# A change to a kernel

A Trainium2 kernel in raw Bass. Each change is traced through the code before it is run; then its result is given, and at the end why.

## The inputs

From the reference program:

~~~python
D_MODEL = 1024
BATCH = 1
SEQ = 256
DEPTH = 2
N_MIXERS = 2
DIFF_HEAD_DIM = 64
DIFF_HEADS = D_MODEL // (2 * DIFF_HEAD_DIM)
MOBA_HEAD_DIM = 64
MOBA_HEADS = D_MODEL // MOBA_HEAD_DIM
MOBA_BLOCK = 256
MOBA_TOPK = 3
Q_BLOCK = 128
MOBA_Q_CHUNK = 16
D_FF = 2816
N_EXPERTS = 8
TOP_K_EXPERTS = 2
D_EXPERT = 3584
NORM_EPS = 1e-6
SUBLN_EPS = 1e-5
N_DIFF_LAYERS = (DEPTH + 1) // 2
N_MOBA_LAYERS = DEPTH // 2
kernel_name = 'hybrid_diffattn_moba_moe_trunk'
_drawn_inputs = setup_inputs
def setup_inputs(seed: int = 0) -> dict:
    key = jax.random.key(seed)
    ks = jax.random.split(key, 18)
    D = D_MODEL
    nrm = jax.random.normal
    return {
        'x': nrm(ks[0], (BATCH, SEQ, D), jnp.float32),
        'norm_mix': 1.0 + 0.02 * nrm(ks[1], (DEPTH, D), jnp.float32),
        'norm_ffn': 1.0 + 0.02 * nrm(ks[2], (DEPTH, D), jnp.float32),
        'diff_w_qkv': nrm(ks[3], (N_DIFF_LAYERS, D, 3 * D), jnp.float32) * D ** -0.5,
        'diff_w_o': nrm(ks[4], (N_DIFF_LAYERS, D, D), jnp.float32) * D ** -0.5,
        'diff_lambda': 0.1 * nrm(ks[5], (N_DIFF_LAYERS, 4, DIFF_HEAD_DIM), jnp.float32),
        'diff_subln': 1.0 + 0.02 * nrm(ks[6], (N_DIFF_LAYERS, 2 * DIFF_HEAD_DIM), jnp.float32),
        'moba_w_qkv': nrm(ks[7], (N_MOBA_LAYERS, D, 3 * D), jnp.float32) * D ** -0.5,
        'moba_w_o': nrm(ks[8], (N_MOBA_LAYERS, D, D), jnp.float32) * D ** -0.5,
        'ffn_w_gate': nrm(ks[9], (N_DIFF_LAYERS, D, D_FF), jnp.float32) * D ** -0.5,
        'ffn_w_up': nrm(ks[10], (N_DIFF_LAYERS, D, D_FF), jnp.float32) * D ** -0.5,
        'ffn_w_down': nrm(ks[11], (N_DIFF_LAYERS, D_FF, D), jnp.float32) * D_FF ** -0.5,
        'moe_router': nrm(ks[12], (N_MOBA_LAYERS, D, N_EXPERTS), jnp.float32) * D ** -0.5,
        'moe_w_gate': nrm(ks[13], (N_MOBA_LAYERS, N_EXPERTS, D, D_EXPERT), jnp.float32) * D ** -0.5,
        'moe_w_up': nrm(ks[14], (N_MOBA_LAYERS, N_EXPERTS, D, D_EXPERT), jnp.float32) * D ** -0.5,
        'moe_w_down': nrm(ks[15], (N_MOBA_LAYERS, N_EXPERTS, D_EXPERT, D), jnp.float32) * D_EXPERT ** -0.5,
        'final_norm': 1.0 + 0.02 * nrm(ks[16], (D,), jnp.float32),
    }
def setup_inputs(seed=0):
    import zlib
    import numpy as np
    out = dict(_drawn_inputs(seed))
    spreads = {}
    factors = {}
    for name, (base, spread) in spreads.items():
        noise = np.random.default_rng([zlib.crc32(name.encode()), seed]).standard_normal(out[name].shape)
        drawn = base * np.exp(spread * noise) if base else spread * noise
        out[name] = __import__('jax').numpy.asarray(drawn.astype(out[name].dtype))
    for name, factor in factors.items():
        out[name] = (out[name] * factor).astype(out[name].dtype)
    return out
~~~

## The kernel

This version passes the check below. Parts that the changes do not touch are left out, as marked.

~~~python
import math
from contextlib import ExitStack
import numpy as np
import concourse.bass as bass
from concourse import mybir
F32 = mybir.dt.float32
F32R = mybir.dt.float32r
I32 = mybir.dt.int32
U32 = mybir.dt.uint32
ALU = mybir.AluOpType
ACT = mybir.ActivationFunctionType
AX = mybir.AxisListType
P = 128
GROUP = 512
RING = 7
HL = 6
AHEAD = 5
GS = 8
SLOT = GS * GROUP
POOL_EVERY = 4
POOL_GS = GS // POOL_EVERY
BIG = 1e30
def trunk(nc, x, norm_mix, norm_ffn, diff_w_qkv, diff_w_o, diff_lambda, diff_subln, moba_w_qkv, moba_w_o,
          ffn_w_gate, ffn_w_up, ffn_w_down, moe_router, moe_w_gate, moe_w_up, moe_w_down, final_norm, out):
    _, T, D = x.shape
    TB = T // P
    KD = D // P
    FF = ffn_w_gate.shape[2]
    E, DE = moe_w_gate.shape[1], moe_w_gate.shape[3]
    W = 512
    NF = -(-FF // W)
    NE = DE // W
    FBW = W // P
    PAIRS = D // P
    UNITS = PAIRS * TB
    EPS, SUB_EPS, SUB = 1e-6, 1e-5, 1.0 - (0.8 - 0.6 * math.exp(0.0))
    LAM_INIT = 0.8 - 0.6 * math.exp(0.0)
    SCALE = 64 ** -0.5
# ... lines 39 to 41 left out
    slots = []
    def cols(w, k, c, n):
        return w[0].rearrange("(k p) n -> p k n", p=P)[:, :, c:c + n]
    def rows(w, r, n):
        return w[0][r:r + n, :].rearrange("(g p) n -> p g n", p=P)
    first_slot = {}
    for layer, (wqkv, wo) in enumerate(((diff_w_qkv, diff_w_o), (moba_w_qkv, moba_w_o))):
# ... lines 49 to 67 left out
    NS = len(slots)
    first_group = [sum(g for _, g in slots[:s]) for s in range(NS + 1)]
    NG = first_group[NS]
    STEPS = UNITS + 2
    FILL = ([5, 3, 4, 3, 3, 3, 3, 3, 3, 2, 0, 0, 0, 1, 1, 1, 0, 0], [5, 3, 4, 3, 3, 3, 3, 3, 3, 2, 0, 0, 0, 1, 1, 1, 1, 1])
    LATE = 2
    HALF_BUILD = 12
    filled = [[first_group[first_slot["qkv", layer] + 2] + sum(FILL[layer][:t]) for t in range(STEPS + 1)]
              for layer in range(2)]
    ends = [[[s for s in range(first_slot["qkv", layer] + 2, first_slot["wo", layer])
              if filled[layer][t] < first_group[s + 1] <= filled[layer][t + 1]] for t in range(STEPS)]
            for layer in range(2)]
    assert all(filled[layer][11] == first_group[first_slot["wo", layer]] for layer in range(2))
    group_of = [(s, g) for s in range(NS) for g in range(slots[s][1])]
    by_pool = [g % POOL_EVERY == POOL_EVERY - 1 for _, g in group_of]
    pool_upto = [sum(by_pool[:n]) for n in range(NG + 1)]
    dve_upto = [n - pool_upto[n] for n in range(NG + 1)]
    item_slots = [("gate", 0), ("up", 0)]
    for c in range(1, NE):
        item_slots += [("gate", c), ("up", c), ("down", c - 1)]
    item_slots += [("down", NE - 1)]
    item_slot = {key: j for j, key in enumerate(item_slots)}
    IS = len(item_slots)
    IG = GS * IS
    LAST_TURN = GS * item_slot["down", NE - 2] + 4
    assert IS % RING == 0 and IG % HL == 0 and all(g == GS for _, g in slots[-RING:])
    with ExitStack() as ctx:
        def sb(name, shape, dt=F32, stack=ctx):
            return stack.enter_context(nc.sbuf_tensor(name, shape, dt))
        def sem(name):
            return ctx.enter_context(nc.semaphore(name))
        ring = sb("ring", [P, RING, SLOT])
        whi = sb("whi", [P, HL, GROUP], F32R)
        wlo = sb("wlo", [P, HL, GROUP], F32R)
        xhi = sb("xhi", [P, KD, T], F32R)
        xlo = sb("xlo", [P, KD, T], F32R)
        res = sb("res", [P, TB, D])
# ... lines 105 to 109 left out
        before = sb("before", [P, P])
# ... lines 111 to 138 left out
        hhi = sb("hhi", [P, FBW, T], F32R)
        hlo = sb("hlo", [P, FBW, T], F32R)
        ihi = sb("ihi", [P, KD, P], F32R)
        ilo = sb("ilo", [P, KD, P], F32R)
# ... lines 143 to 178 left out
        psA = ctx.enter_context(nc.psum_tensor("psA", [P, 2, W], F32))
        psB = ctx.enter_context(nc.psum_tensor("psB", [P, 2, W], F32))
        psY = ctx.enter_context(nc.psum_tensor("psY", [P, 4, W], F32))
# ... lines 182 to 186 left out
        first_half = sem("first_half")
        slot_full = [sem(f"slot_full{r}") for r in range(RING)]
        hi_done = sem("hi_done")
        lo_dve = sem("lo_dve")
        lo_pool = sem("lo_pool")
        group_used = sem("group_used")
        consts = sem("consts")
        gains_T = sem("gains_T")
# ... lines 195 to 252 left out
        def repeat(ap, dim, n):
            layout = [list(d) for d in ap.ap]
            return bass.AP(ap.tensor, ap.offset, layout[:dim] + [[0, n]] + layout[dim:])
        def row_part(t, tb, half):
            return t[:, :, :].rearrange("p k t -> p (k t)")[:, tb * D + half * W:tb * D + (half + 1) * W]
        def place_of(c):
            return slice(c % 2 * P, c % 2 * P + P)
        def flat(t, w):
            return t[:, :, :].rearrange("p b n -> p (b n)")[:, 0:w * TB]
        def hid_parts(c):
            if c % 2 == 0:
                return hhi, hlo
            return [t[:, :, :].rearrange("p (b a) n -> p b (a n)", a=2) for t in (ihi, ilo)]
        def f(ap):
            return ap.bitcast(F32)
        def ring_group(s, g):
            return ring[:, s % RING, g * GROUP:(g + 1) * GROUP]
        def wait_group(eng, n):
            if by_pool[n]:
                eng.wait_ge(lo_pool, pool_upto[n + 1])
            else:
                eng.wait_ge(lo_dve, dve_upto[n + 1])
        def n_items(eng):
            eng.wait_ge(table_set, 1)
            return eng.value_load(extra[0:1, 0:1], min_val=0, max_val=3) + E
        def slot_landed(i, j):
            r = (NS + j) % RING
            dense = sum(1 for s in range(NS) if s % RING == r)
            return i * (16 * IS // RING) + 16 * (dense + j // RING + 1)
        def used_at(i, m):
            return i * IG + (NG + m)
        def wait_item_group(eng, i, m):
            pool_m, rest = divmod(m, POOL_EVERY)
            if rest == POOL_EVERY - 1:
                eng.wait_ge(lo_pool, i * (IG // POOL_EVERY) + (pool_upto[NG] + pool_m + 1))
            else:
                eng.wait_ge(lo_dve, i * (IG - IG // POOL_EVERY) + (dve_upto[NG] + m - pool_m + 1))
        BUILDS = [("norm", 0), ("attn", 0), ("norm", 1), ("norm", 2), ("attn", 1), ("norm", 3)]
        ROWS_BEFORE = [0, 2, 4, 6, None, 8]
        GAIN_ROW = (0, 2 * KD, KD, 3 * KD)
        PARTS = [(half, tb) for half in range(2) for tb in range(TB)]
        ROWS_GAINED = 11
        def turned(b, q):
            if BUILDS[b][0] == "norm":
                return psY[:, q, :]
            return psA[:, q, :] if q < 2 else psY[:, q - 2, :]
        @block.sync
        def _(sp):
            for tb in range(TB):
                sp.dma_start(res[:, tb, :], x[0, tb * P:(tb + 1) * P, :]).then_inc(x_in[tb], 16)
            sp.dma_start(gain_rows[0:2 * KD, :], norm_mix.rearrange("l (k p) -> (l k) p", p=P)).then_inc(gains_in, 16)
            sp.dma_start(gain_rows[2 * KD:4 * KD, :], norm_ffn.rearrange("l (k p) -> (l k) p", p=P)).then_inc(gains_in, 16)
            sp.dma_start(gain_rows[4 * KD:4 * KD + 1, :], diff_subln[:, :]).then_inc(gains_in, 16)
            for s, (src, groups) in enumerate(slots):
                if s == 2:
                    sp.dma_start(lam, diff_lambda[0].partition_broadcast(P)).then_inc(lam_in, 16)
                    sp.dma_start(rt[:, :, :], moe_router[0].rearrange("(k p) e -> p k e", p=P)).then_inc(router_in, 16)
                if s >= RING:
                    n = first_group[s - RING + 1]
                    sp.wait_ge(lo_dve, dve_upto[n])
                    sp.wait_ge(lo_pool, pool_upto[n])
                dst = ring[:, s % RING, 0:groups * GROUP].rearrange("p (k n) -> p k n", n=src.shape[2])
                if s == 0:
                    sp.dma_start(dst[:, 0:KD // 2, :], src[:, 0:KD // 2, :]).then_inc(first_half, 16)
                    dst, src = dst[:, KD // 2:, :], src[:, KD // 2:, :]
                sp.dma_start(dst, src).then_inc(slot_full[s % RING], 16)
            dve_past = sp.alloc_register("dve_past")
            pool_past = sp.alloc_register("pool_past")
            sp.reg_mov(dve_past, dve_upto[NG] + (GS - POOL_GS) * (1 - RING))
            sp.reg_mov(pool_past, pool_upto[NG] + POOL_GS * (1 - RING))
            def load(r, dst, src):
                sp.wait_ge(lo_dve, dve_past)
                sp.wait_ge(lo_pool, pool_past)
                sp.dma_start(dst, src).then_inc(slot_full[r], 16)
                sp.reg_add(dve_past, dve_past, GS - POOL_GS)
                sp.reg_add(pool_past, pool_past, POOL_GS)
            def item(e):
                for j, (kind, c) in enumerate(item_slots):
                    r = (NS + j) % RING
                    if kind == "down":
                        src = moe_w_down[0][e, c * W:(c + 1) * W, :].rearrange("(g p) n -> p g n", p=P)
                    else:
                        w = moe_w_gate if kind == "gate" else moe_w_up
                        src = w[0][e, :, c * W:(c + 1) * W].rearrange("(k p) n -> p k n", p=P)
                    load(r, ring[:, r, :].rearrange("p (k n) -> p k n", n=src.shape[2]), src)
            with sp.Fori(0, E) as i:
                item(i)
            n = n_items(sp)
            with sp.If(n > E):
                with sp.Fori(E, n) as i:
                    e = sp.value_load(extra[0:1, bass.ds(i - (E - 1), 1)], min_val=0, max_val=E - 1)
                    item(e)
            r = NS % RING
            load(r, ring[:, r, 0:2], moe_w_down[0][0, 0:P, 0:2])
            for tb in range(TB):
                sp.wait_ge(out_rows, tb + 1)
                sp.dma_start(out[0, tb * P:(tb + 1) * P, :], rowbuf[:, tb, :]).then_inc(stored, 16)
            sp.wait_ge(stored, 16 * TB)
        @block.scalar
        def _(act):
            split = [0]
            def split_to(n):
                for m in range(split[0], min(n, NG)):
                    s, g = group_of[m]
                    if m == 0:
                        act.wait_ge(first_half, 16)
                    elif g == (0 if s else GS // 2):
                        act.wait_ge(slot_full[s % RING], 16 * (s // RING + 1))
                    if m >= HL:
                        act.wait_ge(group_used, m - HL + 1)
                    nc.scalar.copy(whi[:, m % HL, :], ring_group(s, g)).then_inc(hi_done, 1)
                split[0] = max(split[0], min(n, NG))
            def square_sums(norm):
                for part, (half, tb) in enumerate(PARTS):
                    if norm == 0:
                        act.wait_ge(x_in[tb], 16)
                    elif norm < 4:
                        act.wait_ge(res_done, 4 * (norm - 1) + part + 1)
                    else:
                        act.wait_ge(add_done, n * TB + (part + 1))
                    cs = slice(half * W, (half + 1) * W)
                    nc.scalar.activation(rowbuf[:, tb, cs], res[:, tb, cs], ACT.Square, scale=D ** -0.5,
                                         accum_out=ssq[:, norm, half, tb:tb + 1]).then_inc(ssq_done, 1)
            def build(b, first=0, last=KD // 2):
                kind, j = BUILDS[b]
                for q in range(first, last):
# ... lines 379 to 402 left out
            def copy_probT(layer, u):
                n = UNITS * layer + u
                blocks = (u % TB + 1) * (1 if layer == 0 else 2)
                act.wait_ge(probT_done, n + 1)
                if u >= 2:
                    act.wait_ge(pv_done, n - 1)
                nc.scalar.copy(probsT[:, u % 2, 0:blocks, :], psY[:, 2, 0:blocks * P]).then_inc(probT_out, 1)
            def head_square(u):
                pair, tb = u // TB, u % TB
                at = tb * (PAIRS // 2) + pair % (PAIRS // 2)
                act.wait_ge(o_done, u + 1)
                if u >= 1:
                    act.wait_ge(o_ssq, u)
                nc.scalar.activation(junk[:, :], rowbuf[:, tb, pair * P:(pair + 1) * P], ACT.Square,
                                     accum_out=head_ssq[:, pair // (PAIRS // 2), at:at + 1]).then_inc(o_ssq, 1)
# ... lines 418 to 433 left out
            for layer in range(2):
# ... lines 435 to 467 left out
                if layer == 0:
                    build(2)
                    for c in range(NF):
                        w = width[c]
                        split_to(first_group[gate_slot[c] + 1] + AHEAD)
                        act.wait_ge(group_used, first_group[gate_slot[c] + 1])
                        if c:
                            act.wait_ge(hlo_done, c)
# ... lines 476 to 480 left out
                        if c >= 2:
                            act.wait_ge(group_used, first_group[down_slot[c - 2] + 1])
                        nc.scalar.copy(flat(hid_parts(c)[0], w), flat(hidT, w)).then_inc(hhi_done, 1)
                    split_to(first_group[first_slot["qkv", 1]] + AHEAD)
            act.wait_ge(router_in, 16)
            nc.scalar.copy(rt_hi[:, :, :], rt[:, :, :]).then_inc(rt_split, 1)
            nc.scalar.copy(ident_r[:, :], ident[:, :])
            nc.scalar.copy(count[:, 0, :], ones[:, :])
            nc.scalar.copy(count[:, 1, :], before[:, :]).then_inc(count_set, 1)
            build(5)
            for half in range(2):
# ... lines 492 to 496 left out
                for tb in range(TB):
                    nc.scalar.copy(row_part(xhi, tb, half), rowbuf[:, tb, half * W:(half + 1) * W]).then_inc(rowhi_done, 1)
            def item_split(i, first, last):
                for m in range(first, last):
                    j, g = m // GS, m % GS
                    r = (NS + j) % RING
                    if g == 0:
                        act.wait_ge(slot_full[r], slot_landed(i, j))
                    act.wait_ge(group_used, used_at(i, m - HL + 1))
                    nc.scalar.copy(whi[:, (NG + m) % HL, :], ring[:, r, g * GROUP:(g + 1) * GROUP]).then_inc(hi_done, 1)
            def gather_hi(i, q):
                act.wait_ge(gather_mm, 2 * i + (q + 1))
                nc.scalar.copy(ihi[:, 4 * q:4 * q + 4, :], psY[:, 2 + q, :]).then_inc(ihi_done, 1)
            def hidden_hi(i, c):
                act.wait_ge(m_hidT, i * NE + (c + 1))
                nc.scalar.copy(hhi[:, :, place_of(c)], psB[:, 1, :].rearrange("p (b t) -> p b t", t=P)).then_inc(m_hhi, 1)
            nc.scalar.activation(small[:, 8:9], ones[:, 0:1], ACT.Silu)
            item_split(0, 0, AHEAD)
            gather_hi(0, 0)
            n = n_items(act)
            with act.Fori(0, n) as i:
                done = AHEAD
                for c in range(NE):
# ... lines 520 to 526 left out
                    if c:
                        hidden_hi(i, c - 1)
                    act.wait_ge(group_used, used_at(i, stop - AHEAD))
                    nc.scalar.activation(hid, psA[:, 0, :], ACT.Silu).then_inc(m_silu, 1)
                stop = LAST_TURN + AHEAD
# ... lines 532 to 544 left out
        def _(pool):
            links = [0]
            def link(ins):
                links[0] += 1
                ins.then_inc(chain_pool, 1)
                pool.wait_ge(chain_pool, links[0])
            def select(ap, fill, op, base, pattern, per_row):
                return nc.gpsimd.affine_select(out=ap, in_=ap, compare_op=op, fill=fill, base=base,
                                               pattern=pattern, channel_multiplier=per_row)
# ... lines 554 to 566 left out
                                allow_small_or_imprecise_dtypes=True))
            link(select(dist[:, 0:P], BIG, ALU.is_ge, 0, [[-1, P]], 1))
            select(dist[:, P:3 * P], BIG, ALU.is_ge, P, [[-1, T]], 1).then_inc(consts, 1)
            halved = [0]
            def halve_to(n):
                for m in range(halved[0], min(n, NG)):
                    if by_pool[m]:
                        s, g = group_of[m]
                        pool.wait_ge(hi_done, m + 1)
                        nc.gpsimd.tensor_tensor(wlo[:, m % HL, :], ring_group(s, g), f(whi[:, m % HL, :]),
                                                ALU.subtract).then_inc(lo_pool, 1)
                halved[0] = max(halved[0], min(n, NG))
            def root(norm):
                for tb in range(TB):
                    at = rstd[:, norm, tb:tb + 1]
                    pool.wait_ge(ssq_done, 4 * norm + PARTS.index((0, tb)) + 1)
                    link(nc.gpsimd.tensor_scalar(at, ssq[:, norm, 0, tb:tb + 1], EPS, None, ALU.add))
                    pool.wait_ge(ssq_done, 4 * norm + PARTS.index((1, tb)) + 1)
                    link(nc.gpsimd.tensor_tensor(at, at, ssq[:, norm, 1, tb:tb + 1], ALU.add))
                    nc.gpsimd.tensor_tensor(at, at, halfneg[:, 0:1], ALU.pow).then_inc(rstd_done, 1)
            root(0)
            for half in range(2):
                if half == 0:
                    halve_to(filled[0][UNITS // 2 + 2] + AHEAD)
                else:
                    halve_to(first_group[first_slot["wo", 0] + 1])
                pool.wait_ge(o_ssq, (half + 1) * UNITS // 2)
                at = head_rstd[:, half, :]
                link(nc.gpsimd.tensor_scalar(at, head_ssq[:, half, :], 1.0 / P, SUB_EPS, ALU.mult, ALU.add))
                nc.gpsimd.tensor_tensor(at, at, halfneg[:, 0:PAIRS], ALU.pow).then_inc(o_rstd, 1)
            halve_to(first_group[first_slot["ffn", 0]] + HL)
            root(1)
            halve_to(first_group[first_slot["qkv", 1]] + HL)
            root(2)
            halve_to(NG)
            root(3)
            nc.gpsimd.memset(f(pickT[:, :]), 0.0)
            nc.gpsimd.memset(f(yhi[:, :]), 0.0)
            nc.gpsimd.memset(f(ylo[:, :]), 0.0).then_inc(ylo_done, 2)
            for part, (half, tb) in enumerate(PARTS):
                pool.wait_ge(rowhi_done, part + 1)
                nc.gpsimd.tensor_tensor(row_part(xlo, tb, half), rowbuf[:, tb, half * W:(half + 1) * W],
                                        f(row_part(xhi, tb, half)), ALU.subtract).then_inc(rowlo_done, 1)
            n = n_items(pool)
            with pool.Fori(0, n) as i:
                for m in range(POOL_EVERY - 1, IG, POOL_EVERY):
                    j, g = m // GS, m % GS
                    pool.wait_ge(hi_done, used_at(i, m + 1))
                    nc.gpsimd.tensor_tensor(wlo[:, (NG + m) % HL, :], ring[:, (NS + j) % RING, g * GROUP:(g + 1) * GROUP],
                                            f(whi[:, (NG + m) % HL, :]), ALU.subtract).then_inc(lo_pool, 1)
            root(4)
        @block.vector
        def _(dve):
            links = [0]
            def link(ins):
                links[0] += 1
                ins.then_inc(chain_dve, 1)
                dve.wait_ge(chain_dve, links[0])
            halved = [0]
            def halve_to(n):
                for m in range(halved[0], min(n, NG)):
                    if not by_pool[m]:
                        s, g = group_of[m]
                        dve.wait_ge(hi_done, m + 1)
                        nc.vector.tensor_tensor(wlo[:, m % HL, :], ring_group(s, g), f(whi[:, m % HL, :]),
                                                ALU.subtract).then_inc(lo_dve, 1)
                halved[0] = max(halved[0], min(n, NG))
            def norm_diag(norm):
                for tb in range(TB):
                    dve.wait_ge(rstd_done, TB * norm + tb + 1)
                    nc.vector.tensor_scalar(rowbuf[:, tb, 0:P], ident[:, :], rstd[:, norm, tb:tb + 1], None,
                                            ALU.mult).then_inc(rows_done, 1)
            def build(b, first=0, last=KD // 2):
                kind, j = BUILDS[b]
                for q in range(first, last):
# ... lines 642 to 670 left out
            def combine(u):
                keys = (u % TB + 1) * P
                dve.wait_ge(exp_done, u + 1)
                link(nc.vector.reciprocal(prob_inv[:, 0, u, :], prob_sum[:, 0, u, :]))
                link(nc.vector.tensor_scalar(mix[:, u:u + 1], prob_sum[:, 0, u, 0:1], prob_inv[:, 0, u, 1:2],
                                             small[:, 4:5], ALU.mult, ALU.mult))
                nc.vector.scalar_tensor_tensor(
                    out=probs[:, u % 2, 0, 0:keys], in0=probs[:, u % 2, 1, 0:keys], scalar=mix[:, u:u + 1],
                    in1=probs[:, u % 2, 0, 0:keys], op0=ALU.mult, op1=ALU.add).then_inc(mixed, 1)
            def invert(u):
                dve.wait_ge(exp_done, UNITS + u + 1)
                nc.vector.reciprocal(prob_inv[:, 1, u, :], prob_sum[:, 1, u, :]).then_inc(mixed, 1)
# ... lines 683 to 694 left out
            def norm_heads(half):
                dve.wait_ge(o_rstd, half + 1)
                for tb in range(TB):
                    rows_ = rowbuf[:, tb, half * W:(half + 1) * W].rearrange("p (h d) -> p h d", d=P)
                    factor = head_rstd[:, half, tb * (PAIRS // 2):(tb + 1) * (PAIRS // 2)]
                    ins = nc.vector.tensor_tensor(rows_, rows_, repeat(factor, 2, P), ALU.mult)
                ins.then_inc(rows_done, 1)
            def update_residual(end, bank):
                halve_to(end + AHEAD - 1)
                for half in range(2):
                    dve.wait_ge(group_used, end - 1 + half)
                    for tb in range(TB):
                        r = res[:, tb, half * W:(half + 1) * W]
                        nc.vector.tensor_tensor(r, bank(tb, half), r, ALU.add).then_inc(res_done, 1)
# ... lines 709 to 786 left out
            def expert_rows(half):
                ws = slice(half * W, (half + 1) * W)
                for tb in range(TB):
                    ins = nc.vector.scalar_tensor_tensor(
                        out=rowbuf[:, tb, ws], in0=res[:, tb, ws], scalar=rstd[:, 3, tb:tb + 1], in1=gain[:, ws],
                        op0=ALU.mult, op1=ALU.mult)
                ins.then_inc(rows_done, 1)
# ... lines 794 to 805 left out
            link(ins)
            nc.vector.tensor_tensor(wtmp[:, 1, :], top[:, :, 1], top[:, :, 0], ALU.subtract).then_inc(wdiff, 1)
            link(nc.vector.tensor_copy(top_atf[:, :, :], top_at[:, :, :]))
            link(nc.vector.tensor_tensor(chosen[:, :, :, :], repeat(repeat(expert_no[:, :], 1, TB), 1, 2),
# ... lines 810 to 817 left out
            def first_one_hots(i):
                for tb in range(TB):
                    ins = nc.vector.tensor_scalar(eqA[:, tb, :], slotno[:, :], key[:, 0, tb:tb + 1], None, ALU.is_equal)
                ins.then_inc(pick_set, 1)
# ... lines 822 to 829 left out
                nc.vector.tensor_scalar(key[:, :, :], key[:, :, :], -float(P), None, ALU.add).then_inc(pick_set, 1)
                dve.wait_ge(pick_set, 3 * i + 3)
            def item_halve(i, first, last):
                for m in range(first, last):
                    if m % POOL_EVERY != POOL_EVERY - 1:
                        dve.wait_ge(hi_done, used_at(i, m + 1))
                        g = m % GS
                        nc.vector.tensor_tensor(
                            wlo[:, (NG + m) % HL, :], ring[:, (NS + m // GS) % RING, g * GROUP:(g + 1) * GROUP],
                            f(whi[:, (NG + m) % HL, :]), ALU.subtract).then_inc(lo_dve, 1)
            def gather_lo(i, q):
                dve.wait_ge(ihi_done, 2 * i + (q + 1))
                nc.vector.tensor_tensor(
                    ilo[:, 4 * q:4 * q + 4, :].rearrange("p k t -> p (k t)"), psY[:, 2 + q, :],
                    f(ihi[:, 4 * q:4 * q + 4, :]).rearrange("p k t -> p (k t)"), ALU.subtract).then_inc(ilo_done, 1)
            def hidden_lo(i, c):
                dve.wait_ge(m_hhi, i * NE + (c + 1))
                nc.vector.tensor_tensor(hlo[:, :, place_of(c)], psB[:, 1, :].rearrange("p (b t) -> p b t", t=P),
                                        f(hhi[:, :, place_of(c)]), ALU.subtract).then_inc(m_hlo, 1)
            def add_scattered(i, tb):
                dve.wait_ge(scatter_mm, TB * i + (tb + 1))
                r = res[:, tb, :]
                nc.vector.tensor_tensor(r, psY[:, 2:4, :].rearrange("p b n -> p (b n)"), r, ALU.add).then_inc(add_done, 1)
            first_one_hots(0)
            one_hots(0)
# ... lines 855 to 930 left out
        def _(pe):
            mm = nc.tensor.matmul
            def three(ps, xh, xl, wh, wl, start, stop, shared=False):
                mm(ps, xh, wh, start=start, stop=False, skip_group_check=shared)
                mm(ps, xh, wl, start=False, stop=False, skip_group_check=shared)
                return mm(ps, xl, wh, start=False, stop=stop, skip_group_check=shared)
            def build(b, first=0, last=KD // 2):
                kind, j = BUILDS[b]
                for q in range(first, last):
                    if b == 4:
                        pe.wait_ge(o_done, UNITS + (q // 2 + 1) * UNITS // 2)
                    elif kind == "attn":
                        pe.wait_ge(rows_done, ROWS_BEFORE[b] + q // 2 + 1)
# ... lines 944 to 953 left out
                    ins.then_inc(turn_done, 1)
            def cols_group(s, g, b, ps):
                n = first_group[s] + g
                wait_group(pe, n)
                pe.wait_ge(xlo_done, 4 * b + g // 2 + 1)
                for tb in range(TB):
                    xs = slice(tb * P, (tb + 1) * P)
                    ins = three(ps[:, tb, :], xhi[:, g, xs], xlo[:, g, xs], whi[:, n % HL, :], wlo[:, n % HL, :],
                                g == 0, g == KD - 1)
                ins.then_inc(group_used, 1)
            def turned_group(s, g, b, ps, w=W):
                n, per = first_group[s] + g, GROUP // w
                wait_group(pe, n)
                for kk in range(per):
                    k = per * g + kk
                    pe.wait_ge(xlo_done, 4 * b + k // 2 + 1)
                    for fb in range(w // P):
                        ws = slice(kk * w + fb * P, kk * w + (fb + 1) * P)
                        ins = three(ps[:, fb // 2, (fb % 2) * T:(fb % 2 + 1) * T], whi[:, n % HL, ws],
                                    wlo[:, n % HL, ws], xhi[:, k, :], xlo[:, k, :],
                                    k == 0 and fb % 2 == 0, k == KD - 1, shared=True)
                ins.then_inc(group_used, 1)
            def qkv_group(layer, j, g):
                if g == 0:
                    if j >= 2:
                        pe.wait_ge(qkv_done, 6 * layer + j - 1)
                    elif layer == 0:
                        pe.wait_ge(gains_set, 1)
                (cols_group if j % 3 == 2 else turned_group)(first_slot["qkv", layer] + j, g, 3 * layer,
                                                             psA if j % 2 == 0 else psB)
            def rows_group(s, g, left, outs, first, last):
                n, (k, half) = first_group[s] + g, divmod(g, 2)
                wait_group(pe, n)
                xh, xl = left(k)
                for tb in range(TB):
                    xs = slice(tb * P, (tb + 1) * P)
                    ins = three(outs[tb][:, half, :], xh[:, xs], xl[:, xs], whi[:, n % HL, :],
                                wlo[:, n % HL, :], first and k == 0, last and g >= slots[s][1] - 2)
                ins.then_inc(group_used, 1)
            def rows_slot(s, left, outs, first, last):
                for g in range(slots[s][1]):
                    rows_group(s, g, left, outs, first, last)
            def wo_group(layer, j, g):
                def attn_left(k):
                    if j == 0 and g == 0:
                        pe.wait_ge(xlo_done, 4 * (3 * layer + 1) + 2)
                    elif j == 1:
                        pe.wait_ge(xlo_done, 4 * (3 * layer + 1) + 2 + k // 2 + 1)
                    return xhi[:, 4 * j + k, :], xlo[:, 4 * j + k, :]
                rows_group(first_slot["wo", layer] + j, g, attn_left, (psA, psB), j == 0, j == 1)
            def fill(layer, first, last):
                for n in range(first, last):
                    s, g = group_of[n]
                    if s < first_slot["wo", layer]:
                        qkv_group(layer, s - first_slot["qkv", layer], g)
                    else:
                        wo_group(layer, s - first_slot["wo", layer], g)
# ... lines 1011 to 1120 left out
            def gather(i, q):
                pe.wait_ge(pick_set, 3 * i + 2)
                for k in range(4 * q, 4 * q + 4):
                    for tb in range(TB):
                        for part, rows_ in enumerate((rows_hi, rows_lo)):
                            ins = mm(psY[:, 2 + q, (k % 4) * P:(k % 4 + 1) * P],
                                     rows_[:, tb * D + k * P:tb * D + (k + 1) * P], pick[:, tb, :],
                                     start=tb == 0 and part == 0, stop=tb == TB - 1 and part == 1)
                ins.then_inc(gather_mm, 1)
# ... lines 1130 to 1140 left out
            def hidden_turn(i, c):
                pe.wait_ge(m_hid, i * NE + (c + 1))
                for fb in range(FBW):
                    ins = nc.tensor.transpose(psB[:, 1, fb * P:(fb + 1) * P], hid[:, fb * P:(fb + 1) * P], ident[:, :])
                ins.then_inc(m_hidT, 1)
            def item_slot_products(i, j):
# ... lines 1147 to 1150 left out
                    pe.wait_ge(m_hlo, i * NE + (c + 1))
                for g in range(GS):
                    m = GS * j + g
                    at = (NG + m) % HL
                    wait_item_group(pe, i, m)
                    if m == LAST_TURN:
                        hidden_turn(i, NE - 1)
                        gather(i + 1, 0)
# ... lines 1159 to 1161 left out
                        pe.wait_ge(ilo_done, 2 * i + 2)
                    if kind == "down":
                        k, half = divmod(g, 2)
                        ins = three(psY[:, half, :], hhi[:, k, place_of(c)], hlo[:, k, place_of(c)], whi[:, at, :], wlo[:, at, :],
                                    c == 0 and k == 0, c == NE - 1 and k == FBW - 1)
                    else:
                        ps = (psA if kind == "gate" else psB)[:, 0, :]
                        ins = three(ps, ihi[:, g, :], ilo[:, g, :], whi[:, at, :], wlo[:, at, :], g == 0, g == KD - 1)
                    ins.then_inc(group_used, 1)
            pe.wait_ge(rowlo_done, TB)
            gather(0, 0)
# ... lines 1173 to 1201 left out
_INS = ["x", "norm_mix", "norm_ffn", "diff_w_qkv", "diff_w_o", "diff_lambda", "diff_subln", "moba_w_qkv", "moba_w_o",
        "ffn_w_gate", "ffn_w_up", "ffn_w_down", "moe_router", "moe_w_gate", "moe_w_up", "moe_w_down", "final_norm"]
def kernel(**inputs):
# ... lines 1205 to 1208 left out
    for name in _INS:
        a = np.ascontiguousarray(inputs[name])
        arrays[f"in_{name}"] = a
        args.append(nc.dram_tensor(f"in_{name}", a.shape, mybir.dt.from_np(a.dtype), kind="ExternalInput").ap())
    args.append(nc.dram_tensor("out", inputs["x"].shape, F32, kind="ExternalOutput").ap())
# ... lines 1214 to 1216 left out
~~~

## The check

Each version is built for the chip and then run in the instruction-level simulator with its race detector on. The run must end, and the outputs must be finite and agree with the reference within bounds. A version can fail by a data race, a semaphore race, a deadlock, NaN or inf, wrong values, a read of memory that it has not written, or a refusal by the build. The simulator fills memory that was never written with NaN and refuses most reads of bytes that still belong to an earlier tile. The race detector takes semaphore waits and drains, with what follows from them, as order. Queue order serves between TensorE's matmuls and transposes, except in the row-tile case below; on another engine it does not order a compute instruction's write after an earlier compute instruction's read, whatever the distance. It also counts as data races, when nothing orders them, two engines on one PSUM bank and 32-partition quadrant, reads included; two matmuls from different row tiles of one tiling mode into one bank and quadrant; and two Pool instructions in which different Q7 cores both read or both write the same 16 partitions, the cores being counted from each operand's start partition. A wait on an engine's compute instruction covers its earlier compute instructions. Most reads of SBUF or PSUM bytes last written under another tensor's name are refused, padding included.

## Change 1, to the kernel above

~~~diff
--- before.py
+++ after.py
@@ -13,12 +13,10 @@
 P = 128
 GROUP = 512
 RING = 7
-HL = 6
-AHEAD = 5
+HL = 12
+AHEAD = 8
 GS = 8
 SLOT = GS * GROUP
-POOL_EVERY = 4
-POOL_GS = GS // POOL_EVERY
 BIG = 1e30
 def trunk(nc, x, norm_mix, norm_ffn, diff_w_qkv, diff_w_o, diff_lambda, diff_subln, moba_w_qkv, moba_w_o,
           ffn_w_gate, ffn_w_up, ffn_w_down, moe_router, moe_w_gate, moe_w_up, moe_w_down, final_norm, out):
@@ -79,9 +77,12 @@
             for layer in range(2)]
     assert all(filled[layer][11] == first_group[first_slot["wo", layer]] for layer in range(2))
     group_of = [(s, g) for s in range(NS) for g in range(slots[s][1])]
-    by_pool = [g % POOL_EVERY == POOL_EVERY - 1 for _, g in group_of]
-    pool_upto = [sum(by_pool[:n]) for n in range(NG + 1)]
-    dve_upto = [n - pool_upto[n] for n in range(NG + 1)]
+    single = first_group[first_slot["qkv", 0] + 1]
+    ffn_groups = range(first_group[first_slot["ffn", 0]], first_group[first_slot["qkv", 1]])
+    def hi_piece(m):
+        return 1 if m < single else 2
+    def lo_piece(m):
+        return 1 if m < single else 4 if m in ffn_groups else 2
     item_slots = [("gate", 0), ("up", 0)]
     for c in range(1, NE):
         item_slots += [("gate", c), ("up", c), ("down", c - 1)]
@@ -91,14 +92,17 @@
     IG = GS * IS
     LAST_TURN = GS * item_slot["down", NE - 2] + 4
     assert IS % RING == 0 and IG % HL == 0 and all(g == GS for _, g in slots[-RING:])
+    assert NG % 4 == 0 and all(g % 4 == 0 for _, g in slots)
     with ExitStack() as ctx:
         def sb(name, shape, dt=F32, stack=ctx):
             return stack.enter_context(nc.sbuf_tensor(name, shape, dt))
         def sem(name):
             return ctx.enter_context(nc.semaphore(name))
-        ring = sb("ring", [P, RING, SLOT])
+        raw = ExitStack()
+        ring = [sb(f"ring{r}", [P, SLOT], F32, raw) for r in range(RING)]
+        raw.close()
+        wlo = [sb(f"wlo{r}", [P, SLOT], F32R) for r in range(RING)]
         whi = sb("whi", [P, HL, GROUP], F32R)
-        wlo = sb("wlo", [P, HL, GROUP], F32R)
         xhi = sb("xhi", [P, KD, T], F32R)
         xlo = sb("xlo", [P, KD, T], F32R)
         res = sb("res", [P, TB, D])
@@ -187,8 +191,7 @@
         first_half = sem("first_half")
         slot_full = [sem(f"slot_full{r}") for r in range(RING)]
         hi_done = sem("hi_done")
-        lo_dve = sem("lo_dve")
-        lo_pool = sem("lo_pool")
+        lo_done = sem("lo_done")
         group_used = sem("group_used")
         consts = sem("consts")
         gains_T = sem("gains_T")
@@ -265,13 +268,12 @@
             return [t[:, :, :].rearrange("p (b a) n -> p b (a n)", a=2) for t in (ihi, ilo)]
         def f(ap):
             return ap.bitcast(F32)
-        def ring_group(s, g):
-            return ring[:, s % RING, g * GROUP:(g + 1) * GROUP]
-        def wait_group(eng, n):
-            if by_pool[n]:
-                eng.wait_ge(lo_pool, pool_upto[n + 1])
-            else:
-                eng.wait_ge(lo_dve, dve_upto[n + 1])
+        def part_of(t, s, g, size=1):
+            return t[s % RING][:, g * GROUP:(g + size) * GROUP]
+        def hi_of(m, size=1):
+            return whi[:, m % HL:m % HL + size, :].rearrange("p g n -> p (g n)")
+        def wlo_of(n):
+            return part_of(wlo, *group_of[n])
         def n_items(eng):
             eng.wait_ge(table_set, 1)
             return eng.value_load(extra[0:1, 0:1], min_val=0, max_val=3) + E
@@ -281,12 +283,6 @@
             return i * (16 * IS // RING) + 16 * (dense + j // RING + 1)
         def used_at(i, m):
             return i * IG + (NG + m)
-        def wait_item_group(eng, i, m):
-            pool_m, rest = divmod(m, POOL_EVERY)
-            if rest == POOL_EVERY - 1:
-                eng.wait_ge(lo_pool, i * (IG // POOL_EVERY) + (pool_upto[NG] + pool_m + 1))
-            else:
-                eng.wait_ge(lo_dve, i * (IG - IG // POOL_EVERY) + (dve_upto[NG] + m - pool_m + 1))
         BUILDS = [("norm", 0), ("attn", 0), ("norm", 1), ("norm", 2), ("attn", 1), ("norm", 3)]
         ROWS_BEFORE = [0, 2, 4, 6, None, 8]
         GAIN_ROW = (0, 2 * KD, KD, 3 * KD)
@@ -308,24 +304,18 @@
                     sp.dma_start(lam, diff_lambda[0].partition_broadcast(P)).then_inc(lam_in, 16)
                     sp.dma_start(rt[:, :, :], moe_router[0].rearrange("(k p) e -> p k e", p=P)).then_inc(router_in, 16)
                 if s >= RING:
-                    n = first_group[s - RING + 1]
-                    sp.wait_ge(lo_dve, dve_upto[n])
-                    sp.wait_ge(lo_pool, pool_upto[n])
-                dst = ring[:, s % RING, 0:groups * GROUP].rearrange("p (k n) -> p k n", n=src.shape[2])
+                    sp.wait_ge(group_used, first_group[s - RING + 1])
+                dst = ring[s % RING][:, 0:groups * GROUP].rearrange("p (k n) -> p k n", n=src.shape[2])
                 if s == 0:
                     sp.dma_start(dst[:, 0:KD // 2, :], src[:, 0:KD // 2, :]).then_inc(first_half, 16)
                     dst, src = dst[:, KD // 2:, :], src[:, KD // 2:, :]
                 sp.dma_start(dst, src).then_inc(slot_full[s % RING], 16)
-            dve_past = sp.alloc_register("dve_past")
-            pool_past = sp.alloc_register("pool_past")
-            sp.reg_mov(dve_past, dve_upto[NG] + (GS - POOL_GS) * (1 - RING))
-            sp.reg_mov(pool_past, pool_upto[NG] + POOL_GS * (1 - RING))
+            used_past = sp.alloc_register("used_past")
+            sp.reg_mov(used_past, NG + GS * (1 - RING))
             def load(r, dst, src):
-                sp.wait_ge(lo_dve, dve_past)
-                sp.wait_ge(lo_pool, pool_past)
+                sp.wait_ge(group_used, used_past)
                 sp.dma_start(dst, src).then_inc(slot_full[r], 16)
-                sp.reg_add(dve_past, dve_past, GS - POOL_GS)
-                sp.reg_add(pool_past, pool_past, POOL_GS)
+                sp.reg_add(used_past, used_past, GS)
             def item(e):
                 for j, (kind, c) in enumerate(item_slots):
                     r = (NS + j) % RING
@@ -334,7 +324,7 @@
                     else:
                         w = moe_w_gate if kind == "gate" else moe_w_up
                         src = w[0][e, :, c * W:(c + 1) * W].rearrange("(k p) n -> p k n", p=P)
-                    load(r, ring[:, r, :].rearrange("p (k n) -> p k n", n=src.shape[2]), src)
+                    load(r, ring[r][:, :].rearrange("p (k n) -> p k n", n=src.shape[2]), src)
             with sp.Fori(0, E) as i:
                 item(i)
             n = n_items(sp)
@@ -343,7 +333,7 @@
                     e = sp.value_load(extra[0:1, bass.ds(i - (E - 1), 1)], min_val=0, max_val=E - 1)
                     item(e)
             r = NS % RING
-            load(r, ring[:, r, 0:2], moe_w_down[0][0, 0:P, 0:2])
+            load(r, ring[r][:, :].rearrange("p (k n) -> p k n", n=W), cols(moe_w_gate[0], KD, 0, W))
             for tb in range(TB):
                 sp.wait_ge(out_rows, tb + 1)
                 sp.dma_start(out[0, tb * P:(tb + 1) * P, :], rowbuf[:, tb, :]).then_inc(stored, 16)
@@ -352,16 +342,18 @@
         def _(act):
             split = [0]
             def split_to(n):
-                for m in range(split[0], min(n, NG)):
+                n = min(-(-n // lo_piece(n)) * lo_piece(n), NG)
+                while split[0] < n:
+                    m, size = split[0], hi_piece(split[0])
                     s, g = group_of[m]
                     if m == 0:
                         act.wait_ge(first_half, 16)
                     elif g == (0 if s else GS // 2):
                         act.wait_ge(slot_full[s % RING], 16 * (s // RING + 1))
                     if m >= HL:
-                        act.wait_ge(group_used, m - HL + 1)
-                    nc.scalar.copy(whi[:, m % HL, :], ring_group(s, g)).then_inc(hi_done, 1)
-                split[0] = max(split[0], min(n, NG))
+                        act.wait_ge(group_used, m + size - HL)
+                    nc.scalar.copy(hi_of(m, size), part_of(ring, s, g, size)).then_inc(hi_done, size)
+                    split[0] += size
             def square_sums(norm):
                 for part, (half, tb) in enumerate(PARTS):
                     if norm == 0:
@@ -497,13 +489,12 @@
                 for tb in range(TB):
                     nc.scalar.copy(row_part(xhi, tb, half), rowbuf[:, tb, half * W:(half + 1) * W]).then_inc(rowhi_done, 1)
             def item_split(i, first, last):
-                for m in range(first, last):
+                for m in range(first, last, 2):
                     j, g = m // GS, m % GS
-                    r = (NS + j) % RING
                     if g == 0:
-                        act.wait_ge(slot_full[r], slot_landed(i, j))
-                    act.wait_ge(group_used, used_at(i, m - HL + 1))
-                    nc.scalar.copy(whi[:, (NG + m) % HL, :], ring[:, r, g * GROUP:(g + 1) * GROUP]).then_inc(hi_done, 1)
+                        act.wait_ge(slot_full[(NS + j) % RING], slot_landed(i, j))
+                    act.wait_ge(group_used, used_at(i, m + 2 - HL))
+                    nc.scalar.copy(hi_of(NG + m, 2), part_of(ring, NS + j, g, 2)).then_inc(hi_done, 2)
             def gather_hi(i, q):
                 act.wait_ge(gather_mm, 2 * i + (q + 1))
                 nc.scalar.copy(ihi[:, 4 * q:4 * q + 4, :], psY[:, 2 + q, :]).then_inc(ihi_done, 1)
@@ -567,15 +558,6 @@
                                 allow_small_or_imprecise_dtypes=True))
             link(select(dist[:, 0:P], BIG, ALU.is_ge, 0, [[-1, P]], 1))
             select(dist[:, P:3 * P], BIG, ALU.is_ge, P, [[-1, T]], 1).then_inc(consts, 1)
-            halved = [0]
-            def halve_to(n):
-                for m in range(halved[0], min(n, NG)):
-                    if by_pool[m]:
-                        s, g = group_of[m]
-                        pool.wait_ge(hi_done, m + 1)
-                        nc.gpsimd.tensor_tensor(wlo[:, m % HL, :], ring_group(s, g), f(whi[:, m % HL, :]),
-                                                ALU.subtract).then_inc(lo_pool, 1)
-                halved[0] = max(halved[0], min(n, NG))
             def root(norm):
                 for tb in range(TB):
                     at = rstd[:, norm, tb:tb + 1]
@@ -586,19 +568,12 @@
                     nc.gpsimd.tensor_tensor(at, at, halfneg[:, 0:1], ALU.pow).then_inc(rstd_done, 1)
             root(0)
             for half in range(2):
-                if half == 0:
-                    halve_to(filled[0][UNITS // 2 + 2] + AHEAD)
-                else:
-                    halve_to(first_group[first_slot["wo", 0] + 1])
                 pool.wait_ge(o_ssq, (half + 1) * UNITS // 2)
                 at = head_rstd[:, half, :]
                 link(nc.gpsimd.tensor_scalar(at, head_ssq[:, half, :], 1.0 / P, SUB_EPS, ALU.mult, ALU.add))
                 nc.gpsimd.tensor_tensor(at, at, halfneg[:, 0:PAIRS], ALU.pow).then_inc(o_rstd, 1)
-            halve_to(first_group[first_slot["ffn", 0]] + HL)
             root(1)
-            halve_to(first_group[first_slot["qkv", 1]] + HL)
             root(2)
-            halve_to(NG)
             root(3)
             nc.gpsimd.memset(f(pickT[:, :]), 0.0)
             nc.gpsimd.memset(f(yhi[:, :]), 0.0)
@@ -607,13 +582,6 @@
                 pool.wait_ge(rowhi_done, part + 1)
                 nc.gpsimd.tensor_tensor(row_part(xlo, tb, half), rowbuf[:, tb, half * W:(half + 1) * W],
                                         f(row_part(xhi, tb, half)), ALU.subtract).then_inc(rowlo_done, 1)
-            n = n_items(pool)
-            with pool.Fori(0, n) as i:
-                for m in range(POOL_EVERY - 1, IG, POOL_EVERY):
-                    j, g = m // GS, m % GS
-                    pool.wait_ge(hi_done, used_at(i, m + 1))
-                    nc.gpsimd.tensor_tensor(wlo[:, (NG + m) % HL, :], ring[:, (NS + j) % RING, g * GROUP:(g + 1) * GROUP],
-                                            f(whi[:, (NG + m) % HL, :]), ALU.subtract).then_inc(lo_pool, 1)
             root(4)
         @block.vector
         def _(dve):
@@ -624,13 +592,14 @@
                 dve.wait_ge(chain_dve, links[0])
             halved = [0]
             def halve_to(n):
-                for m in range(halved[0], min(n, NG)):
-                    if not by_pool[m]:
-                        s, g = group_of[m]
-                        dve.wait_ge(hi_done, m + 1)
-                        nc.vector.tensor_tensor(wlo[:, m % HL, :], ring_group(s, g), f(whi[:, m % HL, :]),
-                                                ALU.subtract).then_inc(lo_dve, 1)
-                halved[0] = max(halved[0], min(n, NG))
+                n = min(-(-n // lo_piece(n)) * lo_piece(n), NG)
+                while halved[0] < n:
+                    m, size = halved[0], lo_piece(halved[0])
+                    s, g = group_of[m]
+                    dve.wait_ge(hi_done, m + size)
+                    nc.vector.tensor_tensor(part_of(wlo, s, g, size), part_of(ring, s, g, size), f(hi_of(m, size)),
+                                            ALU.subtract).then_inc(lo_done, size)
+                    halved[0] += size
             def norm_diag(norm):
                 for tb in range(TB):
                     dve.wait_ge(rstd_done, TB * norm + tb + 1)
@@ -830,13 +799,11 @@
                 nc.vector.tensor_scalar(key[:, :, :], key[:, :, :], -float(P), None, ALU.add).then_inc(pick_set, 1)
                 dve.wait_ge(pick_set, 3 * i + 3)
             def item_halve(i, first, last):
-                for m in range(first, last):
-                    if m % POOL_EVERY != POOL_EVERY - 1:
-                        dve.wait_ge(hi_done, used_at(i, m + 1))
-                        g = m % GS
-                        nc.vector.tensor_tensor(
-                            wlo[:, (NG + m) % HL, :], ring[:, (NS + m // GS) % RING, g * GROUP:(g + 1) * GROUP],
-                            f(whi[:, (NG + m) % HL, :]), ALU.subtract).then_inc(lo_dve, 1)
+                for m in range(first, last, 4):
+                    j, g = m // GS, m % GS
+                    dve.wait_ge(hi_done, used_at(i, m + 4))
+                    nc.vector.tensor_tensor(part_of(wlo, NS + j, g, 4), part_of(ring, NS + j, g, 4),
+                                            f(hi_of(NG + m, 4)), ALU.subtract).then_inc(lo_done, 4)
             def gather_lo(i, q):
                 dve.wait_ge(ihi_done, 2 * i + (q + 1))
                 nc.vector.tensor_tensor(
@@ -954,23 +921,22 @@
                     ins.then_inc(turn_done, 1)
             def cols_group(s, g, b, ps):
                 n = first_group[s] + g
-                wait_group(pe, n)
+                pe.wait_ge(lo_done, n + 1)
                 pe.wait_ge(xlo_done, 4 * b + g // 2 + 1)
                 for tb in range(TB):
                     xs = slice(tb * P, (tb + 1) * P)
-                    ins = three(ps[:, tb, :], xhi[:, g, xs], xlo[:, g, xs], whi[:, n % HL, :], wlo[:, n % HL, :],
+                    ins = three(ps[:, tb, :], xhi[:, g, xs], xlo[:, g, xs], hi_of(n), wlo_of(n),
                                 g == 0, g == KD - 1)
                 ins.then_inc(group_used, 1)
             def turned_group(s, g, b, ps, w=W):
                 n, per = first_group[s] + g, GROUP // w
-                wait_group(pe, n)
+                pe.wait_ge(lo_done, n + 1)
                 for kk in range(per):
                     k = per * g + kk
                     pe.wait_ge(xlo_done, 4 * b + k // 2 + 1)
                     for fb in range(w // P):
                         ws = slice(kk * w + fb * P, kk * w + (fb + 1) * P)
-                        ins = three(ps[:, fb // 2, (fb % 2) * T:(fb % 2 + 1) * T], whi[:, n % HL, ws],
-                                    wlo[:, n % HL, ws], xhi[:, k, :], xlo[:, k, :],
+                        ins = three(ps[:, fb // 2, (fb % 2) * T:(fb % 2 + 1) * T], hi_of(n)[:, ws], wlo_of(n)[:, ws], xhi[:, k, :], xlo[:, k, :],
                                     k == 0 and fb % 2 == 0, k == KD - 1, shared=True)
                 ins.then_inc(group_used, 1)
             def qkv_group(layer, j, g):
@@ -983,12 +949,11 @@
                                                              psA if j % 2 == 0 else psB)
             def rows_group(s, g, left, outs, first, last):
                 n, (k, half) = first_group[s] + g, divmod(g, 2)
-                wait_group(pe, n)
+                pe.wait_ge(lo_done, n + 1)
                 xh, xl = left(k)
                 for tb in range(TB):
                     xs = slice(tb * P, (tb + 1) * P)
-                    ins = three(outs[tb][:, half, :], xh[:, xs], xl[:, xs], whi[:, n % HL, :],
-                                wlo[:, n % HL, :], first and k == 0, last and g >= slots[s][1] - 2)
+                    ins = three(outs[tb][:, half, :], xh[:, xs], xl[:, xs], hi_of(n), wlo_of(n), first and k == 0, last and g >= slots[s][1] - 2)
                 ins.then_inc(group_used, 1)
             def rows_slot(s, left, outs, first, last):
                 for g in range(slots[s][1]):
@@ -1151,8 +1116,9 @@
                     pe.wait_ge(m_hlo, i * NE + (c + 1))
                 for g in range(GS):
                     m = GS * j + g
-                    at = (NG + m) % HL
-                    wait_item_group(pe, i, m)
+                    wh, wl = hi_of(NG + m), part_of(wlo, NS + j, g)
+                    if m % 4 == 0:
+                        pe.wait_ge(lo_done, used_at(i, m + 4))
                     if m == LAST_TURN:
                         hidden_turn(i, NE - 1)
                         gather(i + 1, 0)
@@ -1162,11 +1128,11 @@
                         pe.wait_ge(ilo_done, 2 * i + 2)
                     if kind == "down":
                         k, half = divmod(g, 2)
-                        ins = three(psY[:, half, :], hhi[:, k, place_of(c)], hlo[:, k, place_of(c)], whi[:, at, :], wlo[:, at, :],
+                        ins = three(psY[:, half, :], hhi[:, k, place_of(c)], hlo[:, k, place_of(c)], wh, wl,
                                     c == 0 and k == 0, c == NE - 1 and k == FBW - 1)
                     else:
                         ps = (psA if kind == "gate" else psB)[:, 0, :]
-                        ins = three(ps, ihi[:, g, :], ilo[:, g, :], whi[:, at, :], wlo[:, at, :], g == 0, g == KD - 1)
+                        ins = three(ps, ihi[:, g, :], ilo[:, g, :], wh, wl, g == 0, g == KD - 1)
                     ins.then_inc(group_used, 1)
             pe.wait_ge(rowlo_done, TB)
             gather(0, 0)
~~~

### Trace

1. The hunks, in diff order:
- Constants: `HL` 6 to 12, `AHEAD` 5 to 8, `POOL_EVERY` and `POOL_GS` removed.
- Tables: `by_pool`, `pool_upto` and `dve_upto` removed. `single`, `ffn_groups`, `hi_piece`, `lo_piece` and one assert are new.
- SBUF: `ring` becomes seven `ring{r}`, closed at once. Seven `wlo{r}` follow, and the old `wlo` is gone.
- Semaphores: `lo_done` replaces `lo_dve` and `lo_pool`.
- Helpers: `part_of`, `hi_of`, `wlo_of`; `wait_group` and `wait_item_group` go.
- SP: slot reuse waits on `group_used`, with one register. The last load covers a full slot.
- ACT: `split_to` and `item_split` work in pieces.
- Pool: all halving is removed, with `n_items(pool)`.
- DVE: `halve_to` and `item_halve` work in pieces of 1, 2 or 4.
- PE: waits on `lo_done`, and low parts come from `wlo[r]`.

2. Sizes. `qkv` has 6 slots of 8 groups and `wo` 2 of 8. With FF = 2816, five FFN widths are 512 and the last is 256, so gate, up and down give 5·24 + 3·4 = 132 groups. NG = 64 + 132 + 64 = 260 and NS = 34. These counts assume the unprinted slot list follows the printed shapes; the assert `NG % 4 == 0 and all(g % 4 == 0 ...)` agrees. NE = 7, IS = 21, IG = 168, and 168 % 12 = 0, 21 % 7 = 0.

3. Space. The ring was 7·16384 = 114688 bytes and still is, because `wlo{r}` is allocated after `raw.close()`. The old `wlo` of 12288 bytes leaves and `whi` grows by 12288. The net change is zero. Equal sizes in equal order put `wlo{r}` exactly over `ring{r}`.

4. Does the overlay destroy data? DVE reads `part_of(ring, ...)` and writes `part_of(wlo, ...)` at identical addresses, 4 bytes per element, in one instruction. Each element is read before it is replaced. `tensor_tensor` has no two-port mode, according to the Trainium skill's VectorE page, so the split-half traversal that breaks shifted overlaps does not arise, and there is no shift here. ACT's earlier read is covered by `dve.wait_ge(hi_done, m + size)`.

5. Does a read meet the wrong name? PE reads `wlo[r]` after `lo_done`, so DVE was the last writer under that name. ACT and DVE read `ring[r]` after `slot_full`, the DMA being the last writer. Slots of 4 groups leave the upper half stale, but they are read only through g = 3. After the last item, ACT may split 8 groups of the next one: that is 4096 columns of slot 34 % 7 = 6. The final load now writes all 4096 columns under `ring6`. Its source `cols(moe_w_gate[0], KD, 0, W)` takes `w[0]`, giving [D, DE], then [P, 8, 512]. The shape fits, and the load closes the suspicion raised by the old 2-column version.

6. Piece alignment. For m = 0..7 pieces have size 1. From 8 on, high pieces are 2 and m stays even: 8 gives 8:10, 10 gives 10:12, 12 gives 0:2. In FFN, m = 64 gives 4:8, m = 68 gives 8:12, m = 72 gives 0:4. Items start at 260 % 12 = 8, giving 8:12. No piece wraps. Slots are multiples of 4 groups, so no piece crosses a slot and the `g == 0` wait for the slot is never skipped. In slot 0 the wait at g = 4 falls on a size-1 piece.

7. Rounding at boundaries. `lo_piece(n)` is taken at the bound: 63 becomes 64, 64 stays, 195 becomes 196, 196 stays, 197 becomes 198. The loop reaches 64 in twos from 8 and 196 in fours from 64. ACT and DVE share the rule and it is monotone, so DVE does not overtake an ACT bound that was at least as large before.

8. SP reuse. Slot s waits `group_used >= first_group[s - RING + 1]`, so PE has finished slot s − 7. PE waited on `lo_done`, DVE on `hi_done`, and ACT on `slot_full`, which orders the older DMA and both readers. For items `used_past` starts at 260 − 48 = 212, equal to `first_group[28]`, since the last seven slots hold 8 groups. It then grows by 8 per load, and the final load fits the same series. `slot_full[r]` has no second DMA in flight before the first was awaited.

9. `whi` reuse. ACT at m, size 2, waits `group_used` for m − 10, so groups m − 12 and m − 11 are used. DVE's reads of them lie before the PE wait on `lo_done`. In items PE waits only at m % 4 == 0, for `used_at(i, m + 4)`, which covers the four groups until the next wait. All increments of `lo_done` come from DVE, those of `hi_done` from ACT and those of `group_used` from PE, each in order.

10. Deadlock through depth? At the end of FFN, `update_residual` asks for 196 + 7 = 203, rounded to 204. ACT's `split_to(196 + AHEAD)` is also 204, and its last piece needs 192 groups used. Before, the same call went to 201 and needed 195. A rounded call needs at most filled + 9 − 12, that is filled − 3, in pieces of two. The new bounds ask less of PE than the old ones. SP's later release still leaves seven slots, while ACT looks about one slot ahead.

11. Items near the end. `item_slot["down", 5]` = 19, so `LAST_TURN` = 156 and `stop` = 164, below 168 and a multiple of 4. Group 156 needs `lo_done` through 160. Splitting to 164 needs 152 used, which precedes the turn. The next item's 8 groups need IG − 4 = 164 used, reachable with `lo_done` at 164. No cycle appears in the printed lines.

12. `item_halve` steps by 4 and needs `first` and `last` in fours. Its callers are in left-out DVE lines. ACT's visible bounds are `AHEAD` = 8 and `LAST_TURN + AHEAD`, both multiples of 4. A DVE bound of the `AHEAD - 1` kind would misalign, and nothing printed shows one for items. This remains a residual risk.

13. Waits removed with Pool's halving. PE no longer follows Pool through `lo_pool`. Is any constant now unordered? `root(0)` follows all of Pool's constants and raises `rstd_done`; DVE's `norm_diag` waits on it, then raises `rows_done`, on which the norm build path depends. Part of `build` is left out, though the rows counts `ROWS_BEFORE` are kept. The Pool memsets of `pickT`, `yhi` and `ylo` lost the `hi_done` wait for NG, but `root(3)` waits `ssq_done` 16. ACT raised that after `res_done` 12, and DVE after `group_used` 260. That is later than the removed wait. Readers are covered by `pe.wait_ge(rowlo_done, TB)`, which comes after the memsets. `n_items(pool)` guarded only Pool's own loop.

14. Operands. `hi_of` merges adjacent dims, so `[:, ws]` slices a 2-D pattern. The DVE instruction has 2048 columns in SBUF, with all operands starting at partition 0. PE reads F32R low parts that DVE wrote as F32R.

15. Weighing. No fault was found. The riskiest new access is the in-place write of `wlo{r}` over `ring{r}`; `dve.wait_ge(hi_done, m + size)` and SP's `group_used` wait close it. The remaining doubt is the unprinted item bounds on DVE. The forecast is a pass.

Verdict before the run: it passes the check (chance of passing: 82 in 100).

### Result

The version passed the check. It also gave the right result on a Trainium2 chip.

## Why change 1 passed

A near version read memory that it had not written, or went out of bounds:

~~~text
RuntimeError: Attempt to read data for sbuf tensor ring6 (id: 12) accessed memory that's potentially conflicting with
  - wlo6 (line 98, 
~~~

From that version to this one:

~~~diff
--- before.py
+++ after.py
@@ -334,5 +334,5 @@
                     item(e)
             r = NS % RING
-            load(r, ring[r][:, 0:2], moe_w_down[0][0, 0:P, 0:2])
+            load(r, ring[r][:, :].rearrange("p (k n) -> p k n", n=W), cols(moe_w_gate[0], KD, 0, W))
             for tb in range(TB):
                 sp.wait_ge(out_rows, tb + 1)
~~~

The most fragile place is the overlay. `raw.close()` frees `ring{r}`, and `wlo{r}`, equal in size and order, takes the same bytes. The check's rule decides the case: most reads of bytes last written under another tensor's name are refused, and ACT's copies and DVE's subtractions of `ring{r}` are such reads. Every read of `ring{r}` therefore needs a fresh DMA after DVE's `wlo{r}` write.

Inside the loops each slot gets one. The edge is after the last item. ACT splits ahead by `AHEAD` = 8 groups, so `item_split` reads a whole slot of an item that never comes, at `r = NS % RING` = 34 % 7 = 6. The near version loaded only `ring[r][:, 0:2]`. The other columns were last written as `wlo6`, and its run stopped at a read of `ring6` in conflict with `wlo6`. The reader is likely ACT's look-ahead copy; the printed message does not name the instruction, and ACT's loop tail is partly left out.

The passing line loads all 4096 columns, through `cols(moe_w_gate[0], KD, 0, W)`, shaped [P, 8, 512]. Its `sp.wait_ge(group_used, used_past)` puts it after PE's last read of the old `wlo6`. In the earlier kernel, `ring` shared no bytes with `wlo`, so two columns were enough there.

The subtraction itself writes each element over the one it reads, with no shift and no two-port mode for `tensor_tensor`.

The trace in hindsight. Step 5 decided it: it found that ACT may read 8 groups of slot 34 % 7 = 6 after the last item and that the final load covers 4096 columns, which is what the near run confirms. Steps 4 and 8 close the in-place write and the slot reuse. Recounted: NG = 64 + 132 + 64 = 260, `used_past` = 260 − 48 = 212, `LAST_TURN` = 8·19 + 4 = 156. Step 12 rested on left-out callers of `item_halve`, step 13 partly on left-out `build` lines, and step 2 on an unprinted slot list. The pass, together with the right result on the chip, settles those doubts for this version.

To carry over. When a low-part buffer is laid over the raw ring it is computed from, check each look-ahead read past the last iteration: every column that read covers and that was last written under the low part's name must first be rewritten under the ring's name, here by the final dummy load.
